# PSUM bank assignment across the PLE projection, the bias-table matmuls and the first x transposes

A Trainium2 kernel in raw Bass, reviewed for correctness before it was run.

## The reference

~~~python
import math
import jax, jax.numpy as jnp
from jax import lax
import numpy as np
D_MODEL = 2048
BATCH = 1
SEQ = 512
DEPTH = 1
N_HEADS_A = 8
HEAD_DIM_A = 128
D_A = N_HEADS_A * HEAD_DIM_A
MOBA_BLOCK = 256
MOBA_TOPK = 3
Q_CHUNK = 32
N_BUCKETS = 32
MAX_DISTANCE = 128
N_HEADS_B = 8
QK_DIM_B = 128
V_DIM_B = 128
D_B_QK = N_HEADS_B * QK_DIM_B
D_B = N_HEADS_B * V_DIM_B
RET_CHUNK = 128
ROT_BASE = 10000.0
D_PLE = 256
EPS = 1e-6
SPLIT_SIZES = (D_A, D_A, D_A, D_A, D_B_QK, D_B_QK, D_B, D_B, D_MODEL, D_MODEL)
D_IN = sum(SPLIT_SIZES)
kernel_name = 'hybrid_moba_retention_gated_block'
def rms_norm(x, g):
    xf = x.astype(jnp.float32)
    y = xf * lax.rsqrt(jnp.mean(xf * xf, axis=-1, keepdims=True) + EPS)
    return (y * g.astype(jnp.float32)).astype(x.dtype)
def t5_bucket(n):
    max_exact = N_BUCKETS // 2
    nf = jnp.maximum(n, 1).astype(jnp.float32)
    large = max_exact + (jnp.log(nf / max_exact) / math.log(MAX_DISTANCE / max_exact)
                         * (N_BUCKETS - max_exact)).astype(jnp.int32)
    large = jnp.minimum(large, N_BUCKETS - 1)
    return jnp.where(n < max_exact, n, large)
def moba_attention(q, k, v, rel_bias):
    B, S, H, dh = q.shape
    f32 = jnp.float32
    L = MOBA_BLOCK
    nb = -(-S // L)
    s_pad = nb * L
    pad = ((0, 0), (0, s_pad - S), (0, 0), (0, 0))
    qh = jnp.pad(q.astype(f32), pad).transpose(0, 2, 1, 3)
    kb = jnp.pad(k.astype(f32), pad).transpose(0, 2, 1, 3).reshape(B, H, nb, L, dh)
    vb = jnp.pad(v.astype(f32), pad).transpose(0, 2, 1, 3).reshape(B, H, nb, L, dh)
    k_mean = jnp.mean(kb, axis=3)
    gate = jnp.einsum('bhsd,bhnd->bhsn', qh, k_mean)
    q_blk = jnp.arange(s_pad) // L
    past = jnp.arange(nb)[None, :] < q_blk[:, None]
    gate = jnp.where(past[None, None], gate, -jnp.inf)
    n_sel = max(1, min(MOBA_TOPK, nb - 1))
    top_val, top_idx = lax.top_k(gate, n_sel)
    sel_valid = jnp.isfinite(top_val)
    scale = dh ** -0.5
    rel_bias_t = rel_bias.astype(f32).T
    bi = jnp.arange(B)[:, None, None, None]
    hi = jnp.arange(H)[None, :, None, None]
    hi5 = jnp.arange(H)[None, :, None, None, None]
    ar_q = jnp.arange(Q_CHUNK)
    ar_l = jnp.arange(L)
    def chunk(c):
        q0 = c * Q_CHUNK
        qc = lax.dynamic_slice_in_dim(qh, q0, Q_CHUNK, axis=2)
        idx = lax.dynamic_slice_in_dim(top_idx, q0, Q_CHUNK, axis=2)
        valid = lax.dynamic_slice_in_dim(sel_valid, q0, Q_CHUNK, axis=2)
        qpos = q0 + ar_q
        k_sel = kb[bi, hi, idx]
        v_sel = vb[bi, hi, idx]
        s_sel = jnp.einsum('bhqd,bhqnld->bhqnl', qc, k_sel) * scale
        kpos_sel = idx[..., None] * L + ar_l
        dist_sel = qpos[None, None, :, None, None] - kpos_sel
        s_sel = s_sel + rel_bias_t[hi5, t5_bucket(jnp.maximum(dist_sel, 0))]
        s_sel = jnp.where(valid[..., None], s_sel, -jnp.inf)
        blk = q0 // L
        k_own = lax.dynamic_index_in_dim(kb, blk, axis=2, keepdims=False)
        v_own = lax.dynamic_index_in_dim(vb, blk, axis=2, keepdims=False)
        s_own = jnp.einsum('bhqd,bhld->bhql', qc, k_own) * scale
        dist_own = qpos[:, None] - (blk * L + ar_l)[None, :]
        s_own = s_own + rel_bias_t[:, t5_bucket(jnp.maximum(dist_own, 0))][None]
        s_own = jnp.where((dist_own >= 0)[None, None], s_own, -jnp.inf)
        logits = jnp.concatenate([s_sel.reshape(B, H, Q_CHUNK, n_sel * L), s_own], axis=-1)
        probs = jax.nn.softmax(logits, axis=-1)
        p_sel = probs[..., :n_sel * L].reshape(B, H, Q_CHUNK, n_sel, L)
        p_own = probs[..., n_sel * L:]
        return (jnp.einsum('bhqnl,bhqnld->bhqd', p_sel, v_sel)
                + jnp.einsum('bhql,bhld->bhqd', p_own, v_own))
    out = lax.map(chunk, jnp.arange(s_pad // Q_CHUNK))
    out = out.transpose(1, 0, 3, 2, 4).reshape(B, s_pad, H, dh)
    return out[:, :S]
def rotate_pairs(t, cos, sin):
    t2 = t.reshape(t.shape[:-1] + (t.shape[-1] // 2, 2))
    a, b = t2[..., 0], t2[..., 1]
    return jnp.stack([a * cos - b * sin, b * cos + a * sin], axis=-1).reshape(t.shape)
def retention(q, k, v):
    B, S, H, dk = q.shape
    dv = v.shape[-1]
    f32 = jnp.float32
    C = RET_CHUNK
    N = S // C
    pos = jnp.arange(S, dtype=f32)
    theta = 1.0 / (ROT_BASE ** jnp.linspace(0.0, 1.0, dk // 2, dtype=f32))
    ang = pos[:, None] * theta[None, :]
    cos, sin = jnp.cos(ang)[:, None, :], jnp.sin(ang)[:, None, :]
    q = rotate_pairs(q.astype(f32), cos, sin)
    k = rotate_pairs(k.astype(f32), cos, sin) * (dk ** -0.5)
    log_gamma = jnp.log(1.0 - 2.0 ** (-5.0 - jnp.arange(H, dtype=f32)))
    qc = q.reshape(B, N, C, H, dk).transpose(0, 3, 1, 2, 4)
    kc = k.reshape(B, N, C, H, dk).transpose(0, 3, 1, 2, 4)
    vc = v.astype(f32).reshape(B, N, C, H, dv).transpose(0, 3, 1, 2, 4)
    i = jnp.arange(C)
    diff = i[:, None] - i[None, :]
    decay_mask = jnp.where(diff >= 0,
                           jnp.exp(jnp.maximum(diff, 0).astype(f32) * log_gamma[:, None, None]),
                           0.0)
    inner = jnp.einsum('bhncd,bhnmd->bhncm', qc, kc) * decay_mask[None, :, None]
    o_inner = jnp.einsum('bhncm,bhnme->bhnce', inner, vc)
    zeta = jnp.exp((C - 1 - i).astype(f32)[None, :] * log_gamma[:, None])
    kv = jnp.einsum('bhncd,bhnce->bhnde', kc * zeta[None, :, None, :, None], vc)
    chunk_decay = jnp.exp(C * log_gamma)[None, :, None, None]
    def step(R, kv_n):
        return R * chunk_decay + kv_n, R
    _, R_prev = lax.scan(step, jnp.zeros((B, H, dk, dv), f32), kv.transpose(2, 0, 1, 3, 4))
    xi = jnp.exp((i + 1).astype(f32)[None, :] * log_gamma[:, None])
    o_cross = jnp.einsum('bhncd,nbhde->bhnce', qc * xi[None, :, None, :, None], R_prev)
    o = (o_inner + o_cross).reshape(B, H, S, dv)
    o = o * lax.rsqrt(jnp.mean(o * o, axis=-1, keepdims=True) + EPS)
    return o.transpose(0, 2, 1, 3)
def setup_inputs(seed: int = 0) -> dict:
    key = jax.random.key(seed)
    ks = jax.random.split(key, 13)
    f32 = jnp.float32
    nrm = lambda k, shape, s: jax.random.normal(k, shape, f32) * s
    return {
        'x': nrm(ks[0], (BATCH, SEQ, D_MODEL), 1.0),
        'p': nrm(ks[1], (DEPTH, BATCH, SEQ, D_PLE), 1.0),
        'g_mix': 1.0 + nrm(ks[2], (DEPTH, D_MODEL), 0.02),
        'w_in': nrm(ks[3], (DEPTH, D_MODEL, D_IN), D_MODEL ** -0.5),
        'w_a': nrm(ks[4], (DEPTH, D_A, D_MODEL), D_A ** -0.5),
        'w_b': nrm(ks[5], (DEPTH, D_B, D_MODEL), D_B ** -0.5),
        'w_out': nrm(ks[6], (DEPTH, D_MODEL, D_MODEL), D_MODEL ** -0.5),
        'g_ple': 1.0 + nrm(ks[7], (DEPTH, D_MODEL), 0.02),
        'w_ple_gate': nrm(ks[8], (DEPTH, D_MODEL, D_MODEL), D_MODEL ** -0.5),
        'w_ple_proj': nrm(ks[9], (DEPTH, D_PLE, D_MODEL), D_PLE ** -0.5),
        'rel_bias': nrm(ks[10], (N_BUCKETS, N_HEADS_A), 0.5),
        'g_final': 1.0 + nrm(ks[11], (D_MODEL,), 0.02),
    }
def reference(x, p, g_mix, w_in, w_a, w_b, w_out, g_ple, w_ple_gate, w_ple_proj, rel_bias, g_final):
    B, S, _ = x.shape
    split_at = [int(s) for s in np.cumsum(SPLIT_SIZES)[:-1]]
    for i in range(DEPTH):
        h = rms_norm(x, g_mix[i])
        proj = h @ w_in[i]
        q_a, k_a, v_a, z_a, q_b, k_b, v_b, z_b, g_a, g_b = jnp.split(proj, split_at, axis=-1)
        y_a = moba_attention(q_a.reshape(B, S, N_HEADS_A, HEAD_DIM_A),
                             k_a.reshape(B, S, N_HEADS_A, HEAD_DIM_A),
                             v_a.reshape(B, S, N_HEADS_A, HEAD_DIM_A), rel_bias)
        y_a = y_a.reshape(B, S, D_A).astype(x.dtype) * jax.nn.silu(z_a)
        y_b = retention(q_b.reshape(B, S, N_HEADS_B, QK_DIM_B),
                        k_b.reshape(B, S, N_HEADS_B, QK_DIM_B),
                        v_b.reshape(B, S, N_HEADS_B, V_DIM_B))
        y_b = y_b.reshape(B, S, D_B).astype(x.dtype) * jax.nn.silu(z_b)
        merged = jax.nn.sigmoid(g_a) * (y_a @ w_a[i]) + jax.nn.sigmoid(g_b) * (y_b @ w_b[i])
        x = x + merged @ w_out[i]
        hp = rms_norm(x, g_ple[i])
        x = x + jax.nn.sigmoid(hp @ w_ple_gate[i]) * (p[i] @ w_ple_proj[i])
    return rms_norm(x, g_final)
_drawn_inputs = setup_inputs
def setup_inputs(seed=0):
    import zlib
    import numpy as np
    out = dict(_drawn_inputs(seed))
    spreads = {}
    factors = {'g_mix': 4.705, 'g_ple': 8.0, 'rel_bias': 3.112, 'g_final': 2.905}
    for name, (base, spread) in spreads.items():
        noise = np.random.default_rng([zlib.crc32(name.encode()), seed]).standard_normal(out[name].shape)
        drawn = base * np.exp(spread * noise) if base else spread * noise
        out[name] = __import__('jax').numpy.asarray(drawn.astype(out[name].dtype))
    for name, factor in factors.items():
        out[name] = (out[name] * factor).astype(out[name].dtype)
    return out
~~~

## The kernel before

This version passed the check below.

Parts that the change does not touch are left out, as marked.

~~~python
from contextlib import ExitStack
import numpy as np
import concourse.bass as bass
from concourse import mybir
P = 128
S, D = 512, 2048
NH, DH = 8, 128
D_A = NH * DH
D_PLE = 256
EPS = 1e-6
BUCKETS, MAX_DISTANCE = 32, 128
BLOCK = 256
ROT_BASE = 10000.0
CH = 512
KT = D // P
KY = D_A // P
TT = S // P
NC_ = D // CH
RAW = 8
SPLIT = 4
LEAD = SPLIT - 1
GATES = 4 * D_A * 2
REV = 640
MASK = -1.0e30
BIG = 1.0e38
KP = D_PLE // P
HEAD0 = NC_ * KP
MERGE0 = HEAD0 + 2 * NH * KT
MERGE_STEPS = 2 * (KT + KY)
# ... lines 30 to 32 left out
STEPS = LAST0 + 2 * KT
F32, F32R = mybir.dt.float32, mybir.dt.float32r
ACT = mybir.ActivationFunctionType
ALU = mybir.AluOpType
AX = mybir.AxisListType
COPY = ACT.Copy
# ... lines 39 to 59 left out
def hybrid_block(nc, x, p, g_mix, w_in, w_a, w_b, w_out, g_ple, w_ple_gate, w_ple_proj, rel_bias,
# ... lines 61 to 70 left out
    bias_row = nc.dram_tensor("bias_row", [NH, REV], F32)
    bias_rep = nc.dram_tensor("bias_rep", [NH * P * REV + REV], F32)
    ple_kept = nc.dram_tensor("ple_kept", [S, D], F32)
# ... lines 74 to 116 left out
    KIB = 1024
# ... lines 118 to 162 left out
    with ExitStack() as ctx:
        bank = [ctx.enter_context(nc.psum_tensor(f"bank{i}", [P, CH], F32)) for i in range(8)]
        def sem(name):
            return ctx.enter_context(nc.semaphore(name))
# ... lines 167 to 212 left out
        G_HEAD = NC_
        G_MERGE = G_HEAD + 2 * NH
        G_OUT = G_MERGE + 4 * NC_
        G_GATE = G_OUT + NC_
        R_HEAD = NC_
        R_MERGE = R_HEAD + 2 * NH
        R_OUT = R_MERGE + 2 * NC_
        R_GATE = R_OUT + NC_
# ... lines 221 to 225 left out
        def _(sp):
            sp.dma_start(ident[:, :], c_ident).then_inc(ident_landed, 16)
            def vectors():
                with nc.allow_non_contiguous_dma(reason="two [2048] vectors, once"):
                    sp.dma_start(gmix_col[:, :], g_mix.rearrange("l (c p) -> p (l c)", p=P)).then_inc(small_landed, 16)
                    sp.dma_start(gple_col[:, :], g_ple.rearrange("l (c p) -> p (l c)", p=P)).then_inc(small_landed, 16)
                sp.dma_start(rel_sb[:, :], rel_bias).then_inc(rel_landed, 16)
                sp.dma_start(onehot[:, :], c_onehot).then_inc(rel_landed, 16)
                sp.dma_start(mask_row[:, :], c_mask).then_inc(rel_landed, 16)
            def load(step_mod, step, src, waits=True, pairs=False):
                slot = step_mod % RAW
                if waits:
                    sp.wait_ge(lo_ready, step - (RAW - 1))
                dst = raw[:, slot, :].rearrange("p (t c) -> p t c", c=src.shape[-1])
                if pairs:
# ... lines 241 to 248 left out
            for n in range(NC_):
                for k in range(KP):
                    if n == 0:
                        sp.dma_start(p_nat[:, :, k * P:(k + 1) * P],
                                     p2d[:, k * P:(k + 1) * P].rearrange("(t p) d -> p t d", p=P)).then_inc(p_landed[k], 16)
                    load(KP * n + k, KP * n + k, weights(W_pp, k, n), waits=False)
            for t in range(TT):
                sp.dma_start(x_nat[:, t, :], x2d[t * P:(t + 1) * P, :]).then_inc(x_landed[t], 16)
            vectors()
            for k in range(KT):
                load(k, HEAD0 + k, head_weights(k, 0, 0))
            sp.wait_ge(bias_added, 2)
            sp.dma_start(bias_row[:, :], bias_vec[:, :]).then_inc(bias_stored, 16)
            sp.wait_ge(bias_stored, 16)
            sp.dma_start(bias_rep[0:NH * P * REV].rearrange("(h i r) -> h i r", h=NH, i=P),
# ... lines 264 to 335 left out
        def _(pe):
            def passes(acc, st_hi, st_lo, mv_hi, mv_lo, first, last):
                pe.matmul(acc, st_hi, mv_hi, start=first, stop=False)
                pe.matmul(acc, st_hi, mv_lo, start=False, stop=False)
                return pe.matmul(acc, st_lo, mv_hi, start=False, stop=last)
            def parts_ready(step):
                pe.wait_ge(hi_ready, step + 1)
                pe.wait_ge(lo_ready, step + 1)
            def transposed_step(step_mod, step, accs, a_hi, a_lo, first, last, free=None):
                slot = step_mod % SPLIT
                parts_ready(step)
                for j in range(4):
                    if first and free is not None:
                        free(j)
                    hi, lo = w_hi[:, slot, j * P:(j + 1) * P], w_lo[:, slot, j * P:(j + 1) * P]
                    mm = passes(accs[j][:, :], hi, lo, a_hi, a_lo, first, last)
                    if last and j < 3:
                        mm.then_inc(acc_done, 1)
                mm.then_inc(step_done, 1)
            def natural_step(step_mod, step, accs, a_hi, a_lo, first, last, free=None, tiles=range(TT)):
                slot = step_mod % SPLIT
                parts_ready(step)
                for t in tiles:
                    if first and free is not None:
                        free(t)
                    mm = passes(accs[t][:, :], a_hi[:, t * P:(t + 1) * P], a_lo[:, t * P:(t + 1) * P],
                                w_hi[:, slot, :], w_lo[:, slot, :], first, last)
                    if last and t != tiles[-1]:
                        mm.then_inc(acc_done, 1)
                mm.then_inc(step_done, 1)
            low, high = bank[0:4], bank[4:8]
            pe.wait_ge(ident_landed, 16)
            for c in range(KP):
                pe.wait_ge(p_landed[c], 16)
                for t in range(TT):
                    mm = pe.transpose(bank[6 + c][:, t * P:(t + 1) * P], p_nat[:, t, c * P:(c + 1) * P], ident[:, :])
                mm.then_inc(p_turned, 1)
            for n in range(NC_):
                for k in range(KP):
                    if n == 0:
                        pe.wait_ge(p_hi, k + 1)
                        pe.wait_ge(p_lo, k + 1)
                    step = n * KP + k
                    natural_step(step, step, low, pT_hi[:, k, :], pT_lo[:, k, :], k == 0, k == KP - 1,
                                 lambda t: pe.wait_ge(bank_read[t], n) if n else None)
            pe.wait_ge(rel_landed, 48)
            for i in range(2):
                half = slice(i * REV // 2, (i + 1) * REV // 2)
                pe.matmul(bank[4 + i][0:NH, 0:REV // 2], rel_sb[:, :], onehot[:, half],
                          start=True, stop=True).then_inc(bias_mm, 1)
            def turn_x(c):
                if c >= 4:
                    pe.wait_ge(h_lo, c - 3)
                elif c < 2:
                    pe.wait_ge(bias_added, c + 1)
                for t in range(TT):
                    if c == 0:
                        pe.wait_ge(scaled, t + 1)
                    mm = pe.transpose(high[c % 4][:, t * P:(t + 1) * P], x_nat[:, t, c * P:(c + 1) * P], ident[:, :])
                mm.then_inc(x_turned, 1)
            def values_turned(J):
                pe.wait_ge(bank_read[2], J + (R_HEAD + 1))
                for t in range(TT):
                    mm = pe.transpose(high[3][:, t * P:(t + 1) * P], v_sb[:, t * P:(t + 1) * P], ident[:, :])
                mm.then_inc(v_turned, 1)
            def attention(k, J):
                if k == 0:
                    pe.wait_ge(y_ready, J + 1)
                    values_turned(J)
                if k == 1:
                    pe.wait_ge(bank_read[0], J + (R_HEAD + 1))
                    pe.wait_ge(bank_read[1], J + (R_HEAD + 1))
                    pe.wait_ge(k_mean_ready, J + 1)
                    for i in range(2):
                        pe.matmul(high[0][:, CH - 2 + i:CH - 1 + i], q_sb[:, (2 + i) * P:(3 + i) * P], k_mean[:, :],
                                  start=True, stop=True)
                    pe.matmul(high[0][:, 0:P], q_sb[:, 0:P], k_sb[:, 0:P], start=True, stop=True
                              ).then_inc(scores_done, 1)
                if k == 2:
                    pe.wait_ge(qk_hi, J * 2 + 2)
                    pe.wait_ge(qk_lo, J * 2 + 2)
                    for t in (1, 2):
                        tile = slice(t * P, (t + 1) * P)
                        passes(high[t][:, 0:(t + 1) * P], q_hi[:, tile], q_lo[:, tile],
                               k_hi[:, 0:(t + 1) * P], k_lo[:, 0:(t + 1) * P], True, True).then_inc(scores_done, 1)
                if k == 3:
                    pe.wait_ge(v_lo_ready, J * 2 + 2)
                    passes(high[3][:, :], q_hi[:, 3 * P:], q_lo[:, 3 * P:], k_hi[:, :], k_lo[:, :], True, True
                           ).then_inc(scores_done, 1)
                for t, at_k in enumerate((8, 9, 10, 11)):
# ... lines 426 to 440 left out
            def retention(k, J):
# ... lines 442 to 444 left out
                if k == 4:
                    pe.wait_ge(rotated, (J - NH) * 2 + 3)
                    pe.wait_ge(qk_hi, J * 2 + 2)
                    pe.wait_ge(qk_lo, J * 2 + 2)
                    pe.wait_ge(v_lo_ready, J * 2 + 2)
                    for kt in range(TT - 1):
                        tile = slice(kt * P, (kt + 1) * P)
                        passes(high[kt][:, 0:S - kt * P], k_hi[:, tile], k_lo[:, tile],
                               q_hi[:, kt * P:], q_lo[:, kt * P:], True, True).then_inc(scores_done, 1)
                    pe.matmul(high[3][:, 0:P], k_sb[:, 3 * P:], q_sb[:, 3 * P:], start=True, stop=True
                              ).then_inc(scores_done, 1)
                if k == 9:
                    pe.wait_ge(v_hi_ready, J + 1)
                    pe.wait_ge(probs_ready, J * TT + TT)
                    pe.wait_ge(w_hi_ready, (J - NH) * 2 + 2)
                    pe.wait_ge(w_lo_ready, (J - NH) * 2 + 2)
                    for kt in range(TT - 1):
                        a = decayed_at(kt)
                        passes(high[0][:, kt * P:], v_hi[:, kt, :], v_lo[:, kt, :],
                               probs_hi[:, a:a + S - kt * P], probs_lo[:, a:a + S - kt * P], kt == 0, False)
                    pe.matmul(high[0][:, (TT - 1) * P:], v_last[:, :], probs[:, decayed_at(TT - 1):], start=False,
                              stop=True).then_inc(pv_done, 1)
                if k == 11:
                    pe.wait_ge(osq_ready, (J - NH) * 2 + 2)
                    pe.wait_ge(osq_split, J - NH + 1)
                    pe.matmul(high[1][:, :], ones[:, :], osq_hi[:, :], start=True, stop=False)
                    pe.matmul(high[1][:, :], ones[:, :], osq_lo[:, :], start=False, stop=True).then_inc(mean_done, 1)
            def head_group(G, job):
                def free(j):
                    pe.wait_ge(bank_read[j], G + R_HEAD)
                for k in range(KT):
                    if isinstance(G, int) and G == 0:
                        pe.wait_ge(h_hi, k + 1)
                        pe.wait_ge(h_lo, k + 1)
                    transposed_step(k, G * KT + (HEAD0 + k), low, hT_hi[:, k, :], hT_lo[:, k, :], k == 0, k == KT - 1,
                                         free)
                    job(k)
            for c in range(4):
                turn_x(c)
            head_group(0, lambda k: turn_x(k + 4) if k + 4 < KT else None)
            with pe.Fori(1, NH) as h:
                head_group(h, lambda k: attention(k, h - 1))
            head_group(NH, lambda k: attention(k, NH - 1))
            with pe.Fori(NH + 1, 2 * NH) as G:
                head_group(G, lambda k: retention(k, G - 1))
            def merge_group(n, base, job):
                def free_low(g):
                    return lambda j: pe.wait_ge(bank_read[j], g)
                def free_high(g, always):
                    return lambda j: pe.wait_ge(merge_read[j], g) if always else None
                for k in range(KT):
                    transposed_step(k, base + k, low, hT_hi[:, k, :], hT_lo[:, k, :], k == 0, k == KT - 1,
                                         free_low(2 * n + R_MERGE))
                    job(k)
                first_chunk = isinstance(n, int) and n == 0
                for k in range(KY):
                    if first_chunk and k == 0:
                        pe.wait_ge(y_hi, NH)
                        pe.wait_ge(y_lo, NH)
                        pe.wait_ge(y_ready, 2 * NH + 1)
                    transposed_step(k, base + (KT + k), high, yT_hi[:, k, :], yT_lo[:, k, :], k == 0, k == KY - 1,
                                         free_high(2 * n, not first_chunk))
                for k in range(KT):
                    transposed_step(k, base + (KT + KY + k), low, hT_hi[:, k, :], hT_lo[:, k, :], k == 0,
                                         k == KT - 1, free_low(2 * n + (R_MERGE + 1)))
                for k in range(KY):
# ... lines 511 to 556 left out
            for half in range(2):
                tiles = (2 * half, 2 * half + 1)
                for k in range(KT - SPLIT * half):
                    natural_step(k, LAST0 + half * KT + k, low, yT_hi[:, k, :], yT_lo[:, k, :], k == 0, k == KT - 1,
                                 lambda t: pe.wait_ge(bank_read[t], NC_ - 1 + R_GATE), tiles)
            for t in tiles:
                for k in range(KT - SPLIT, KT):
# ... lines 564 to 569 left out
                if t == tiles[0]:
                    mm.then_inc(acc_done, 1)
        def tile_landed(eng, mod, step):
            use = step // RAW * 16 if isinstance(step, int) else (step - mod) * (16 // RAW)
            eng.wait_ge(raw_landed[mod], use + 16)
        def parts_free(eng, step):
            if not (isinstance(step, int) and step < SPLIT):
                eng.wait_ge(step_done, step - (SPLIT - 1))
        def raw_view(tile, pairs):
            return tile.rearrange("p (j c two) -> p j two c", j=4, two=2) if pairs else tile
# ... lines 580 to 582 left out
        def _(act):
            def split_hi(mod, step, pairs=False):
                if isinstance(step, int) and step >= STEPS:
                    return
                mod = mod % RAW
                tile_landed(act, mod, step)
                parts_free(act, step)
                act.activation(split_view(w_hi[:, mod % SPLIT, :], pairs), raw_view(raw[:, mod, :], pairs), COPY
                               ).then_inc(hi_ready, 1)
            def x_rms(t):
                act.wait_ge(x_landed[t], 16)
                act.activation(sq_junk[:, :], x_nat[:, t, :], ACT.Square, accum_out=sq_x[:, t:t + 1]).then_inc(sq_done, 1)
                act.wait_ge(sq_done, t + 1)
                act.activation(rms_x[:, t:t + 1], sq_x[:, t:t + 1], ACT.Sqrt, bias=eps_col[:, :], scale=1.0 / D
                               ).then_inc(rms_done, 1)
            for c in range(KP):
                split_hi(c, c)
                act.wait_ge(p_turned, c + 1)
                act.activation(pT_hi[:, c, :], bank[6 + c][:, :], COPY).then_inc(p_hi, 1)
            for k in range(KP, LEAD):
                split_hi(k, k)
            act.wait_ge(ones_set, 2)
            for n in range(NC_):
                for k in range(KP):
                    step = n * KP + k
                    split_hi(step + LEAD, step + LEAD)
                if n == 1:
                    x_rms(1)
                if n == 2:
                    x_rms(3)
                for t in (0, 1):
                    wait_sums(act, t, n, None)
                    act.activation(ple_out[:, t, n * CH:(n + 1) * CH], bank[t][:, :], COPY, scale=0.5
                                   ).then_inc(bank_read[t], 1)
                if n == 0:
                    x_rms(0)
                if n == 1:
                    x_rms(2)
            for n in range(NC_):
                for t in range(TT):
                    act.wait_ge(bank_read[t], n + 1)
                act.dma_start(ple_kept[:, n * CH:(n + 1) * CH].rearrange("(t p) c -> p t c", p=P),
                              ple_out[:, :, n * CH:(n + 1) * CH]).then_inc(ple_stored, 16)
            def h_part(c):
                act.wait_ge(x_turned, c + 1)
                act.wait_ge(small_landed, 32)
                act.activation(hT_hi[:, c, :], bank[4 + c % 4][:, :], COPY, scale=gmix_col[:, c:c + 1]).then_inc(h_hi, 1)
            def part_hi(src, dst):
                act.activation(dst, src, COPY).then_inc(qk_hi, 1)
            def values_hi(J):
                act.wait_ge(v_turned, J + 1)
                act.activation(v_hi[:, :, :].rearrange("p t d -> p (t d)"), bank[7][:, :], COPY).then_inc(v_hi_ready, 1)
            def attention(k, J):
                if k == 0:
                    act.wait_ge(bank_read[0], J + (R_HEAD + 1))
                    part_hi(q_sb[:, :], q_hi[:, :])
                    act.wait_ge(bank_read[1], J + (R_HEAD + 1))
                    part_hi(k_sb[:, :], k_hi[:, :])
                if k == 1:
                    values_hi(J)
                for t in range(TT):
                    if k == 4 + t:
                        act.wait_ge(max_ready, J * TT + (t + 1))
# ... lines 646 to 654 left out
            def y_part(k, J):
                if k == 15:
                    act.wait_ge(y_ready, J + 2)
                    act.activation(yT_hi[:, bass.ds(J, 1), :].rearrange("p j s -> p (j s)"), y32[:, :], COPY).then_inc(y_hi, 1)
            def retention(k, J):
                b = J - NH
# ... lines 661 to 667 left out
                for i in range(2):
                    if k == 6 + i:
                        act.wait_ge(probs_ready, J * TT + (2 * i + 2))
                        cols = slice(decayed_at(2 * i), decayed_at(2 * i + 2))
                        act.activation(probs_hi[:, cols], probs[:, cols], COPY).then_inc(w_hi_ready, 1)
                if k == 10:
                    act.wait_ge(pv_done, J + 1)
# ... lines 675 to 680 left out
            def head_group(G, job, pairs, next_pairs):
# ... lines 682 to 686 left out
                if not first:
                    act.wait_ge(scores_done, G * TT)
                act.activation(q_sb[:, :], bank[0][:, :], COPY, scale=float(DH) ** -0.5).then_inc(bank_read[0], 1)
                wait_sums(act, 2, G + G_HEAD, None)
                if not first:
                    act.wait_ge(v_turned, G)
                act.activation(v_sb[:, :], bank[2][:, :], COPY).then_inc(bank_read[2], 1)
                act.wait_ge(bank_read[3], G + (R_HEAD + 1))
                if not first:
# ... lines 696 to 707 left out
            def merge_group(n, base, job):
# ... lines 709 to 712 left out
                for j in range(4):
                    wait_sums(act, j, n * 4 + G_MERGE, base + (KT - 1))
                    if not first_chunk:
                        act.wait_ge(merged_ready, n * 4 + (j - 3))
                    act.activation(g_tanh[:, j, :], bank[j][:, :], ACT.Tanh, scale=0.5).then_inc(bank_read[j], 1)
                for k in range(KY + KT):
                    split_hi(k + LEAD, base + (KT + k + LEAD))
                for j in range(4):
                    wait_sums(act, j, n * 4 + (G_MERGE + 2), base + (2 * KT + KY - 1))
                    act.wait_ge(merge_read[j], n * 2 + 1)
                    act.activation(g_tanh[:, j, :], bank[j][:, :], ACT.Tanh, scale=0.5).then_inc(bank_read[j], 1)
                for k in range(KY):
                    split_hi(k + LEAD, base + (2 * KT + KY + k + LEAD))
# ... lines 726 to 729 left out
            def merged_part(c):
                act.wait_ge(merged_ready, c + 1)
                if c == 0:
                    act.wait_ge(step_done, OUT0 - KY)
                act.activation(hT_hi[:, c, :], merged[:, c, :], COPY, scale=0.5).then_inc(m_hi, 1)
            def hp_part(c):
                act.wait_ge(x1_turned, c + 1)
                act.activation(yT_hi[:, c, :], bank[4 + c % 4][:, :], COPY, scale=gple_col[:, c:c + 1]).then_inc(hp_hi, 1)
            def x1_square(n, t):
                act.wait_ge(bank_read[t], R_OUT + n + 1)
# ... lines 740 to 837 left out
        def _(dve):
            def split_lo(mod, step, pairs=False):
                if isinstance(step, int) and step >= STEPS:
                    return
                mod = mod % RAW
                tile_landed(dve, mod, step)
                parts_free(dve, step)
                dve.wait_ge(hi_ready, step + 1)
                dve.tensor_tensor(split_view(w_lo[:, mod % SPLIT, :], pairs), raw_view(raw[:, mod, :], pairs),
                                  split_view(w_hi[:, mod % SPLIT, :].bitcast(F32), pairs),
                                  ALU.subtract).then_inc(lo_ready, 1)
            dve.memset(eps_col[:, :], EPS).then_inc(ones_set, 1)
            dve.memset(ones[:, :].bitcast(F32), 1.0 / P).then_inc(ones_set, 1)
            dve.memset(k_sum[:, :], 0.0).then_inc(y_ready, 1)
            dve.memset(k_mean[:, :], 0.0).then_inc(rotated, 1)
            def x_scale(t):
                dve.wait_ge(rms_done, t + 1)
                dve.reciprocal(inv_x[:, t:t + 1], rms_x[:, t:t + 1]).then_inc(inv_done, 1)
                dve.wait_ge(inv_done, t + 1)
                dve.tensor_scalar(x_nat[:, t, :], x_nat[:, t, :], inv_x[:, t:t + 1], None, ALU.mult).then_inc(scaled, 1)
            for c in range(KP):
                split_lo(c, c)
                dve.wait_ge(p_hi, c + 1)
                dve.tensor_tensor(pT_lo[:, c, :], bank[6 + c][:, :], pT_hi[:, c, :].bitcast(F32), ALU.subtract
                                  ).then_inc(p_lo, 1)
            for k in range(KP, LEAD):
                split_lo(k, k)
            for n in range(NC_):
                for k in range(KP):
                    split_lo(n * KP + k + LEAD, n * KP + k + LEAD)
                if n in (1, 2):
                    x_scale(2 * (n - 1))
                for t in (2, 3):
                    wait_sums(dve, t, n, n * KP + KP - 1)
                    dve.tensor_scalar(ple_out[:, t, n * CH:(n + 1) * CH], bank[t][:, :], 0.5, None, ALU.mult
                                      ).then_inc(bank_read[t], 1)
                if n in (1, 2):
                    x_scale(2 * n - 1)
            for i in range(2):
                half = slice(i * REV // 2, (i + 1) * REV // 2)
                dve.wait_ge(bias_mm, i + 1)
                dve.tensor_tensor(bias_vec[:, half], bank[4 + i][0:NH, 0:REV // 2], mask_row[:, half], ALU.add
                                  ).then_inc(bias_added, 1)
            def h_part(c):
                dve.wait_ge(h_hi, c + 1)
                dve.scalar_tensor_tensor(out=hT_lo[:, c, :], in0=bank[4 + c % 4][:, :], scalar=gmix_col[:, c:c + 1],
                                         in1=hT_hi[:, c, :].bitcast(F32), op0=ALU.mult, op1=ALU.subtract
                                         ).then_inc(h_lo, 1)
            def silu(J):
                dve.wait_ge(tanh_ready, J + 1)
                dve.scalar_tensor_tensor(out=z_half[:, :], in0=z_tanh[:, :], scalar=1.0, in1=z_half[:, :],
                                         op0=ALU.add, op1=ALU.mult).then_inc(zs_ready, 1)
            def part_lo(J, i, src, hi, dst):
                dve.wait_ge(qk_hi, J * 2 + (i + 1))
                dve.tensor_tensor(dst, src, hi.bitcast(F32), ALU.subtract).then_inc(qk_lo, 1)
            def values_lo(J):
                dve.wait_ge(v_hi_ready, J + 1)
                dve.tensor_tensor(v_lo[:, :, :].rearrange("p t d -> p (t d)"), bank[7][:, :],
                                  v_hi[:, :, :].rearrange("p t d -> p (t d)").bitcast(F32), ALU.subtract
                                  ).then_inc(v_lo_ready, 1)
                dve.tensor_copy(v_last[:, :], bank[7][:, (TT - 1) * P:]).then_inc(v_lo_ready, 1)
            def y_part(k, J):
                if k == 15:
                    dve.wait_ge(y_hi, J + 1)
                    dve.tensor_tensor(yT_lo[:, bass.ds(J, 1), :].rearrange("p j s -> p (j s)"), y32[:, :],
                                      yT_hi[:, bass.ds(J, 1), :].rearrange("p j s -> p (j s)").bitcast(F32),
                                      ALU.subtract).then_inc(y_lo, 1)
            def attention(k, J):
                if k == 0:
                    dve.wait_ge(bank_read[1], J + (R_HEAD + 1))
                    dve.tensor_reduce(k_sum[:, :], k_sb[:, 0:BLOCK], AX.X, ALU.add).then_inc(k_summed, 1)
                    dve.wait_ge(k_summed, J + 1)
                    dve.tensor_scalar(k_mean[:, :], k_sum[:, :], float(DH) ** 0.5 / BLOCK, None, ALU.mult
                                      ).then_inc(k_mean_ready, 1)
                    part_lo(J, 0, q_sb[:, :], q_hi[:, :], q_lo[:, :])
# ... lines 913 to 917 left out
                if k == 2:
# ... lines 919 to 921 left out
                    dve.wait_ge(gate_finite, J + 1)
                    dve.tensor_scalar(cap[:, :], finite[:, :], 2 * BIG, -BIG, ALU.mult, ALU.add).then_inc(cap_ready, 1)
                for t in range(TT):
                    a, n = score_at(t), (t + 1) * P
                    tab = (TT - 1 - t) * P
                    if k == 3 + t:
# ... lines 928 to 930 left out
                        if past:
                            dve.wait_ge(cap_ready, J + 1)
                            dve.scalar_tensor_tensor(out=probs[:, a:a + past], in0=bank[4 + t][:, 0:past],
                                                     scalar=cap[:, t - 2:t - 1], in1=table[:, tab:tab + past],
                                                     op0=ALU.min, op1=ALU.add).then_inc(biased, 1)
                        dve.tensor_tensor(probs[:, a + past:a + n], bank[4 + t][:, past:n], table[:, tab + past:tab + n],
                                          ALU.add).then_inc(biased, 1)
                        dve.wait_ge(biased, J * 6 + (1, 2, 4, 6)[t])
                        dve.tensor_reduce(neg_max[:, t:t + 1], probs[:, a:a + n], AX.X, ALU.max, negate=True
# ... lines 940 to 956 left out
                if k == 14:
                    dve.wait_ge(pv_done, J + 1)
                    dve.tensor_tensor(y32[:, :], bank[4][:, :], z_half[:, :], ALU.mult).then_inc(y_ready, 1)
                y_part(k, J)
            def retention(k, J):
# ... lines 962 to 970 left out
                for i, src in enumerate((q_sb, k_sb)):
                    if k == i:
                        dve.wait_ge(bank_read[i], J + (R_HEAD + 1))
                        dve.wait_ge(rotated, b * 2 + (i + 1))
                        dve.tensor_tensor(rot_cos[:, :], src[:, :], cos_sb[:, :], ALU.mult).then_inc(rot_cos_done, 1)
                        for lo, hi in ((0, 64), (64, 0)):
                            dve.tensor_tensor(rot_sin[lo:lo + 64, :], src[hi:hi + 64, :], sin_sb[hi:hi + 64, :], ALU.mult
                                              ).then_inc(rot_sin_done, 1)
                        dve.wait_ge(rot_cos_done, b * 2 + (i + 1))
                        dve.wait_ge(rot_sin_done, b * 4 + (2 * i + 2))
                        dve.tensor_tensor(src[:, :], rot_cos[:, :], rot_sin[:, :], ALU.add).then_inc(rotated, 1)
                for kt in range(TT):
                    if k == 5 + kt // 2:
# ... lines 984 to 998 left out
                if k == 13:
                    dve.wait_ge(root_ready, b + 1)
                    dve.reciprocal(o_rms[:, :], o_rms[:, :]).then_inc(oinv_ready, 1)
                    dve.tensor_tensor(y32[:, :], bank[4][:, :], z_half[:, :], ALU.mult).then_inc(gated, 1)
                    dve.wait_ge(oinv_ready, b + 1)
                    dve.wait_ge(gated, b + 1)
                    dve.tensor_tensor(y32[:, :], y32[:, :], o_rms[:, :], ALU.mult).then_inc(y_ready, 1)
                y_part(k, J)
            def head_group(G, job, pairs, next_pairs):
# ... lines 1008 to 1015 left out
                wait_sums(dve, 3, G + G_HEAD, G * KT + (HEAD0 + KT - 1))
                dve.tensor_scalar(z_half[:, :], bank[3][:, :], 0.5, None, ALU.mult).then_inc(bank_read[3], 1)
            for c in range(4):
                h_part(c)
# ... lines 1020 to 1028 left out
            def merge_group(n, base, job):
# ... lines 1030 to 1034 left out
                for j in range(4):
                    wait_sums(dve, j, n * 4 + (G_MERGE + 1), base + (KT + KY - 1))
                    dve.wait_ge(bank_read[j], n * 2 + (R_MERGE + 1))
                    dve.scalar_tensor_tensor(out=merged[:, bass.ds(n * 4 + j, 1), :].rearrange("p j s -> p (j s)"),
                                             in0=g_tanh[:, j, :], scalar=1.0, in1=bank[4 + j][:, :],
                                             op0=ALU.add, op1=ALU.mult).then_inc(merge_read[j], 1)
                for k in range(KT + KY):
                    split_lo(k + LEAD, base + (KT + KY + k + LEAD))
# ... lines 1043 to 1045 left out
                for j in range(4):
                    wait_sums(dve, j, n * 4 + (G_MERGE + 3), base + (MERGE_STEPS - 1))
                    dve.wait_ge(bank_read[j], n * 2 + (R_MERGE + 2))
                    dve.scalar_tensor_tensor(out=g_tanh[:, j, :], in0=g_tanh[:, j, :], scalar=1.0,
                                             in1=bank[4 + j][:, :], op0=ALU.add, op1=ALU.mult).then_inc(merge_read[j], 1)
                    dve.wait_ge(merge_read[j], n * 2 + 2)
                    tile = merged[:, bass.ds(n * 4 + j, 1), :].rearrange("p j s -> p (j s)")
                    dve.tensor_tensor(tile, tile, g_tanh[:, j, :], ALU.add).then_inc(merged_ready, 1)
            merge_group(0, MERGE0, lambda k: retention(k, 2 * NH - 1))
            def merged_part(c):
# ... lines 1056 to 1067 left out
            for n in range(NC_):
# ... lines 1069 to 1078 left out
                for t in range(TT):
                    wait_sums(dve, t, G_OUT + n, OUT0 + n * KT + KT - 1)
                    chunk = x_res[:, t, n * CH:(n + 1) * CH]
                    dve.tensor_tensor(chunk, bank[t][:, :], chunk, ALU.add).then_inc(bank_read[t], 1)
            def x2_times_g(t, n):
                dve.wait_ge(x2_sq, n * TT + (t + 1))
                chunk = x_res[:, t, bass.ds(n * CH, CH)]
                dve.tensor_tensor(chunk, chunk, gfin[:, bass.ds(n * CH, CH)], ALU.mult).then_inc(x2_scaled, 1)
            def x2(t, n):
                dve.wait_ge(bank_read[t], n + (R_GATE + 1))
# ... lines 1089 to 1092 left out
                chunk = x_res[:, t, bass.ds(n * CH, CH)]
                dve.tensor_tensor(chunk, chunk, pg_tanh[:, t, :], ALU.add).then_inc(x2_ready, 1)
            def gate_chunk(n):
                first = isinstance(n, int) and n == 0
                for k in range(KT):
                    split_lo(k + LEAD, n * KT + (GATE0 + k + LEAD))
                    if first:
                        if k in (4, 7, 10, 13):
                            hp_part((NC_ - 1) * 4 + (k - 4) // 3)
                        if k == 5:
                            dve.wait_ge(x1_sq, NC_ * TT)
                            dve.tensor_reduce(sum1[:, :], sq1[:, :, :], AX.X, ALU.add).then_inc(sum1_ready, 1)
                        if k == 8:
                            dve.wait_ge(rms1_ready, 1)
                            dve.reciprocal(inv1[:, :], rms1[:, :]).then_inc(inv1_ready, 1)
                            dve.wait_ge(inv1_ready, 1)
                            dve.tensor_scalar(half1[:, :], inv1[:, :], 0.5, None, ALU.mult).then_inc(half1_ready, 1)
                    else:
                        x2_of_chunk(k, n - 1)
# ... lines 1112 to 1122 left out
            def last_sum(t):
                dve.wait_ge(x2_sq, last * TT + t + 1)
                dve.tensor_reduce(sum2[:, t:t + 1], sq2[:, t, :], AX.X, ALU.add).then_inc(sum2_ready, 1)
            def last_inv(t):
                dve.wait_ge(rms2_ready, t + 1)
                dve.reciprocal(inv2[:, t:t + 1], rms2[:, t:t + 1]).then_inc(inv2_ready, 1)
            def last_scale(t):
                dve.wait_ge(inv2_ready, t + 1)
                dve.scalar_tensor_tensor(out=x_res[:, t, last * CH:], in0=x_res[:, t, last * CH:], scalar=inv2[:, t:t + 1],
                                         in1=gfin[:, last * CH:], op0=ALU.mult, op1=ALU.mult).then_inc(last_ready, 1)
                if t >= 2:
                    chunk = x_res[:, t, (last - 1) * CH:last * CH]
                    dve.tensor_scalar(chunk, chunk, inv2[:, t:t + 1], None, ALU.mult).then_inc(last_ready, 1)
            for k in range(KT):
                split_lo(k + LEAD, LAST0 + k + LEAD)
# ... lines 1138 to 1157 left out
INPUTS = ["x", "p", "g_mix", "w_in", "w_a", "w_b", "w_out", "g_ple", "w_ple_gate", "w_ple_proj", "rel_bias",
          "g_final"]
def kernel(**inputs):
# ... lines 1161 to 1166 left out
    for name, a in given.items():
        arrays[f"in_{name}"] = a
        args[name] = nc.dram_tensor(f"in_{name}", a.shape, mybir.dt.from_np(a.dtype), kind="ExternalInput").ap()
    out = nc.dram_tensor("out", inputs["x"].shape, F32, kind="ExternalOutput").ap()
# ... lines 1171 to 1174 left out
~~~

## The change

The PLE projection at the start of the kernel ran its four column chunks through banks 0–3 only, so each chunk's matmuls waited for the previous chunk's evacuation. The change alternates chunks between banks 0–3 and banks 4–7, so the tensor engine can fill one half while ScalarE and VectorE empty the other. The relative-bias matmuls move to banks 0 and 1. The waits before the x transposes and before the first head group are adapted to the new owners of the banks.

~~~diff
--- before.py
+++ after.py
@@ -375,20 +375,20 @@
                     if n == 0:
                         pe.wait_ge(p_hi, k + 1)
                         pe.wait_ge(p_lo, k + 1)
                     step = n * KP + k
-                    natural_step(step, step, low, pT_hi[:, k, :], pT_lo[:, k, :], k == 0, k == KP - 1,
-                                 lambda t: pe.wait_ge(bank_read[t], n) if n else None)
+                    natural_step(step, step, high if n % 2 else low, pT_hi[:, k, :], pT_lo[:, k, :], k == 0,
+                                 k == KP - 1, lambda t: pe.wait_ge(bank_read[t], n - 1) if n > 1 else None)
             pe.wait_ge(rel_landed, 48)
             for i in range(2):
                 half = slice(i * REV // 2, (i + 1) * REV // 2)
-                pe.matmul(bank[4 + i][0:NH, 0:REV // 2], rel_sb[:, :], onehot[:, half],
+                pe.matmul(bank[i][0:NH, 0:REV // 2], rel_sb[:, :], onehot[:, half],
                           start=True, stop=True).then_inc(bias_mm, 1)
             def turn_x(c):
                 if c >= 4:
                     pe.wait_ge(h_lo, c - 3)
-                elif c < 2:
-                    pe.wait_ge(bias_added, c + 1)
+                else:
+                    pe.wait_ge(bank_read[c], NC_)
                 for t in range(TT):
                     if c == 0:
                         pe.wait_ge(scaled, t + 1)
                     mm = pe.transpose(high[c % 4][:, t * P:(t + 1) * P], x_nat[:, t, c * P:(c + 1) * P], ident[:, :])
@@ -473,8 +473,10 @@
                 def free(j):
                     pe.wait_ge(bank_read[j], G + R_HEAD)
                 for k in range(KT):
                     if isinstance(G, int) and G == 0:
+                        if k == 0:
+                            pe.wait_ge(bias_added, 2)
                         pe.wait_ge(h_hi, k + 1)
                         pe.wait_ge(h_lo, k + 1)
                     transposed_step(k, G * KT + (HEAD0 + k), low, hT_hi[:, k, :], hT_lo[:, k, :], k == 0, k == KT - 1,
                                          free)
@@ -611,9 +613,9 @@
                 if n == 2:
                     x_rms(3)
                 for t in (0, 1):
                     wait_sums(act, t, n, None)
-                    act.activation(ple_out[:, t, n * CH:(n + 1) * CH], bank[t][:, :], COPY, scale=0.5
+                    act.activation(ple_out[:, t, n * CH:(n + 1) * CH], bank[4 * (n % 2) + t][:, :], COPY, scale=0.5
                                    ).then_inc(bank_read[t], 1)
                 if n == 0:
                     x_rms(0)
                 if n == 1:
@@ -868,16 +870,16 @@
                 if n in (1, 2):
                     x_scale(2 * (n - 1))
                 for t in (2, 3):
                     wait_sums(dve, t, n, n * KP + KP - 1)
-                    dve.tensor_scalar(ple_out[:, t, n * CH:(n + 1) * CH], bank[t][:, :], 0.5, None, ALU.mult
+                    dve.tensor_scalar(ple_out[:, t, n * CH:(n + 1) * CH], bank[4 * (n % 2) + t][:, :], 0.5, None, ALU.mult
                                       ).then_inc(bank_read[t], 1)
                 if n in (1, 2):
                     x_scale(2 * n - 1)
             for i in range(2):
                 half = slice(i * REV // 2, (i + 1) * REV // 2)
                 dve.wait_ge(bias_mm, i + 1)
-                dve.tensor_tensor(bias_vec[:, half], bank[4 + i][0:NH, 0:REV // 2], mask_row[:, half], ALU.add
+                dve.tensor_tensor(bias_vec[:, half], bank[i][0:NH, 0:REV // 2], mask_row[:, half], ALU.add
                                   ).then_inc(bias_added, 1)
             def h_part(c):
                 dve.wait_ge(h_hi, c + 1)
                 dve.scalar_tensor_tensor(out=hT_lo[:, c, :], in0=bank[4 + c % 4][:, :], scalar=gmix_col[:, c:c + 1],
~~~

## The check

The check is the build for the chip, then a run in the instruction-level simulator with its race detector on. The run must end, and the outputs must be finite and agree with the reference within bounds. The ways it can end:

A. it passes
B. a data race: two accesses to the same memory (SBUF, PSUM or DRAM) that nothing orders, a PSUM bank conflict among them
C. a semaphore race: a wait that different increments can meet, or an increment or clear that is not ordered with a wait and can change what the wait sees
D. deadlock or hang: instructions wait on each other for ever, whether the build finds the cycle, the simulator stops, or the run times out
E. NaN or inf turns up in an output or on the way
F. wrong values: finite, but they differ from the reference by more than the check allows
G. a read of memory that was never written or still holds another tile's data, or an access out of bounds
H. the build refuses the kernel: no space, an operand or instruction that the hardware rules do not allow, or a check of the builder such as low-precision accumulation
I. the chip stops the program with an error

## The review, before the run

The main risk is PSUM reuse, so each bank's tenants are followed in PE program order.

**Banks 6 and 7, p transposes then chunk 1.** ACT and DVE read `bank[6 + c]` into `pT_hi` and `pT_lo`. Chunk 0 waits `p_hi` and `p_lo` up to 2 before chunk 1 writes the high banks. Safe. Banks 4 and 5 have no earlier tenant.

**Chunk 2 on low, chunk 3 on high.** The guard is `bank_read[t] >= n - 1`. Chunk 2 waits for 1, which is chunk 0's evacuation. Chunk 3 waits for 2, which is chunk 1's. ACT alone increments `bank_read[0]` and `bank_read[1]` in this phase, and DVE alone increments 2 and 3, each in chunk order. The counts are right. Both readers use `bank[4 * (n % 2) + t]`, which matches the writer.

**x transposes.** `turn_x(c)` for c < 4 waits `bank_read[c] >= NC_`, which is chunk 3's read of bank 4 + c. Safe. From c = 4 on, `h_lo` still covers both readers, because DVE's `h_part` waits for `h_hi`.

**First head group.** `free(j)` asks `bank_read[j] >= R_HEAD = 4`, and the new `bias_added >= 2` covers DVE's reads of the bias sums in banks 0 and 1. Safe.

**Bias matmuls in banks 0 and 1.** This is the place that deserves the least trust. The previous tenant is chunk 2, and ACT evacuates it with `act.activation(ple_out[:, t, ...], bank[4 * (n % 2) + t]...)`, raising `bank_read[0]` and `bank_read[1]` to 3. The only wait directly before the write is `pe.wait_ge(rel_landed, 48)`. Earlier PE waits must therefore supply the ordering:
- Chunk 3's `free(t)` demands only `bank_read[t] >= 2`, so it proves chunk 1 was read, not chunk 2.
- Chunk 3 runs steps 6 and 7, so it needs `hi_ready >= 8` and `lo_ready >= 8`. In ACT's n = 2 trip, `split_hi(7)` and `split_hi(8)` come first, then `x_rms(3)`, and only then the two bank reads. `hi_ready = 8` is met before those reads.
- DVE's `split_lo(7)` needs the same `hi_ready` and `step_done >= 4`. DVE's earlier `x_scale(1)` needs `rms_done >= 2`, which ACT posts in trip n = 1. None of these reaches past ACT's chunk 2 reads.
- `rel_landed` comes from SP loads issued after the PLE weights and x. Those loads have no wait on ACT.

So PE's `start=True` write to `bank[0][0:NH, 0:320]`, and the same for bank 1, is unordered with ACT's chunk 2 read of those banks. The bytes overlap on partitions 0–7, columns 0–319. The Trainium skill's PSUM page says a TensorE write and a ScalarE read of one bank and quadrant must be kept apart by software.

Before the change the bias used banks 4 and 5, which had no earlier tenant, so no wait was needed. The missing guard is `bank_read[0] >= 3` and `bank_read[1] >= 3`. In real time the slow vector loads may often delay PE long enough, but that is not an ordering edge for a race detector.

**Deadlock.** `turn_x` now waits for chunk 3's evacuation. ACT's preceding `split_hi(9)` and `split_hi(10)` need `step_done` 6 and 7, and chunk 3 supplies up to 8. Their raw tiles need `lo_ready` of at most 3. DVE's bias adds follow its chunk loop and precede `h_part`, and PE issues the bias matmuls before `turn_x`. No cycle.

**Semaphores.** `acc_done` and `step_done` keep one producer and cumulative counts, even though PE runs further ahead. `bias_mm` and `bias_added` keep their counts.

**Shapes and numerics.** 320 fp32 columns fit a bank. Every group starts with `start=True`. Operand dtypes are unchanged, and no unwritten bytes are read.

Chances: A 7%, B 86%, C 2%, D 1%, E 0.5%, F 2%, G 0.5%, H 0.5%, I 0.5%.

Forecast: B

## The result

The version failed with a data race.

~~~text
PsumBankConflict: PSUM bank conflict (core 0): Activation READ(bank0) and the earlier PE WRITE(bank0) both use PSUM bank 0, partitions 0-31, and nothing orders them: the earlier instruction is PE instruction #105 and engine Activation is only synchronized with PE instructions through #71. Two engines may not access one 2048-byte PSUM bank within the same 32-partition quadrant at the same time, reads included and whether or not their bytes overlap (here partitions 0-7 on PE and 0-127 on Activation): the bank is one single-ported RAM per partition and the hardware does not arbitrate. On trn2 the NEFF runs to completion and NRT reports TRAINIUM_NC_ERROR_TYPE_PSUM_COLLISION (NRT_EXEC_COMPLETED_WITH_ERR, code 1004), a colliding read can return corrupted data and a colliding Activation or DVE write is mostly dropped; measured for every pairing of a PE write, an Activation read or write and a DVE read or write in one block, clean across quadrants and across banks. Order the two with a semaphore wait, or put them on different banks. (neuron-cc's scheduler fences such pairs, in a pass concourse does not run; Tile serializes the accesses to each PSUM bank.)
Prior Instruction I-1508 :  PE Matmult wait:S[rel_landed]>=48 out=[dt.float32@bank0_set:[[512, 8], [1, 320]]] in=[dt.float32@onehot_85_set:[[640, 32], [1, 320]], dt.float32@rel_sb_88_set:[[8, 32], [1, 8]]] start_tensor_calc=True stop_tensor_calc=True tile_size=(32, 32) tile_position=(0, 0)  update:S[bias_mm]++1
Current Instruction I-6267 : ACT Activation wait:S[acc_done]>=7 out=[dt.float32@ple_out_118_set+1024:[[8192, 128], [1, 512]]] in=[dt.float32@bank0_set:[[512, 128], [1, 512]], 0, 0.5, 0] func=ActivationFunctionType.Copy  update:S[bank_read0]++1
~~~

## The repair

A later version passed the same check. Against the failing version:

~~~diff
--- before.py
+++ after.py
@@ -375,18 +375,19 @@
                     if n == 0:
                         pe.wait_ge(p_hi, k + 1)
                         pe.wait_ge(p_lo, k + 1)
                     step = n * KP + k
                     natural_step(step, step, high if n % 2 else low, pT_hi[:, k, :], pT_lo[:, k, :], k == 0,
                                  k == KP - 1, lambda t: pe.wait_ge(bank_read[t], n - 1) if n > 1 else None)
             pe.wait_ge(rel_landed, 48)
             for i in range(2):
                 half = slice(i * REV // 2, (i + 1) * REV // 2)
+                pe.wait_ge(bank_read[i], NC_ - 1)
                 pe.matmul(bank[i][0:NH, 0:REV // 2], rel_sb[:, :], onehot[:, half],
                           start=True, stop=True).then_inc(bias_mm, 1)
             def turn_x(c):
                 if c >= 4:
                     pe.wait_ge(h_lo, c - 3)
                 else:
                     pe.wait_ge(bank_read[c], NC_)
                 for t in range(TT):
                     if c == 0:
~~~

## Why

**The fault.** The change moved the bias sums to `pe.matmul(bank[i][0:NH, 0:REV // 2], ...)`, that is, to banks 0 and 1. In the version before, they went to banks 4 and 5, which had no earlier tenant, so `pe.wait_ge(rel_landed, 48)` was enough. Now banks 0 and 1 last held chunk 2 of the PLE projection (n = 2, even, so `low`). ACT still has to read that chunk out. No line before the bias matmuls makes PE wait for that read.

**Which read the message names.** Its output is `ple_out` at `+1024`, which is column n * CH with n = 2 and CH = 512. It reads bank 0 and raises `bank_read0`, so t = 0. Each chunk posts three `acc_done` increments, so chunk 2's first tile is complete at 2 * 3 + 1 = 7, which matches `wait:S[acc_done]>=7`.

**Which write.** Counting only matmuls and transposes, the p transposes are KP * TT = 8 instructions. A chunk is 2 * 4 * 3 = 24, so four chunks are 96. The first bias matmul is therefore number 8 + 96 + 1 = 105, as printed.

ACT's view of PE ends at chunk 2's last pass into tile 0. That is 8 + 48 for chunks 0 and 1, 12 for chunk 2's k = 0, and 3 for tile 0 at k = 1: 71, as printed. Everything from 72 to 105 is unordered against this read from ACT's side.

**Why PE could get there.** After chunk 2, PE runs chunk 3 into the high banks. Its guard is `bank_read[t] >= n - 1`, or 2, which proves that chunk 1 was read. Its steps 6 and 7 need `hi_ready` up to 8. ACT posts that with `split_hi(7)`, the first split of its n = 2 trip.

In that trip ACT still has `split_hi(8)`, `x_rms(3)` and then the read of bank 0 ahead of it. `rel_landed` is raised by SP's loads and depends on nothing in ACT. The message calls the PE write the earlier access, so in this run PE did reach the bias matmul first.

The old chunk loop waited for `bank_read[t] >= n` before every reuse. The relaxed guard is correct for chunks that alternate halves. It covers only the next chunk on the same half, and the bias matmuls are a further tenant of the low half.

**The repair.** It adds one line, `pe.wait_ge(bank_read[i], NC_ - 1)`, before each bias matmul. NC_ - 1 is 3. ACT alone raises `bank_read[0]` and `bank_read[1]` in this phase, once per chunk in order, so 3 means that chunk 2's read of bank i has completed.

This is the missing edge itself, so it cures the race rather than hiding it. The loop covers bank 0 with i = 0 and bank 1 with i = 1. It adds no cycle, because ACT's chunk 2 reads need nothing from the bias matmuls. The later version passed. Every other line in that diff is unchanged context.

**Not settled.** The run stopped at bank 0. By the code bank 1 had the same hole, against ACT's next read (t = 1), but no message shows it. The values that the failing version would have produced are also not shown.

## On a chip

Yes, it could do harm on a chip. By the Trainium skill's PSUM page and the tool message, a TensorE write that overlaps a ScalarE read in one bank and quadrant raises a collision (status 1004) and can corrupt the read. By the code, a write that lands wholly before the read would put bias sums, scaled by 0.5, into partitions 0–7, columns 1024–1343 of `ple_out` for tile 0 with no error; how often either happens on silicon is not shown.

## The review in hindsight

The forecast was right, and it named the pair that the tool reported: the bias write to bank 0 against ACT's chunk 2 read. The deciding step was to list the previous tenant of the moved bank and then test each earlier PE wait as a possible substitute. `free(t)` in chunk 3 reaches only 2, and `hi_ready` of 8 is met before ACT's reads.

One side remark was weak. The review said that "the slow vector loads may often delay PE long enough". The run had the PE write first.

The code points the same way. ACT's read comes after `x_rms(3)`, which waits for `x_landed[3]`, the last x load that SP issues before `vectors()`. ACT then does a Square over 2048 columns and a Sqrt before it reads the bank. The delay therefore falls on ACT as well, and the remark should not have been made without comparing the two sides. It did not affect the verdict, since the review rested it on ordering edges and not on timing.

## What to carry to other kernels

When an operation moves to another PSUM bank, list the bank's previous tenant and every engine that reads it, and look in the writer's stream for waits that prove each of those reads is done. A place that needed no wait on a fresh bank needs that proof on a reused bank. When a loop goes from one set of banks to two, the reuse wait inside the loop loosens by one trip. In neither form here does it prove that the last chunk on a bank was read, so for code after the loop count the semaphore value that the last user of each bank reaches.
